# A change to a kernel

A Trainium2 kernel in raw Bass. Each change is traced through the code before it is run; then its result is given, and at the end why.

## The inputs

From the reference program:

~~~python
D_MODEL = 1024
BATCH = 1
SEQ = 256
DEPTH = 1
CHUNK = 64
D_SSM = D_MODEL // 2
SSM_GROUP = 16
N_GROUPS = D_SSM // SSM_GROUP
STATE = 64
N_HEADS = 8
HEAD_DIM = 64
D_ATTN = N_HEADS * HEAD_DIM
D_IN = D_SSM + 3 * D_ATTN
D_FF = 4 * D_MODEL
Q_BLOCK = 128
EPS = 1e-6
DT_MIN = 1e-3
DT_MAX = 1e-1
DEPTH_2 = 2
MLA_HEADS = 8
MLA_NOPE = 64
MLA_ROPE = 32
MLA_V = 64
MLA_Q_RANK = 256
MLA_KV_RANK = 128
NSA_HEADS = 8
NSA_KV_HEADS = 2
NSA_HPG = NSA_HEADS // NSA_KV_HEADS
NSA_HD = 64
NSA_ROT = NSA_HD // 4
L_CMP = 32
S_CMP = 16
CMP_HIDDEN = 128
L_SLC = 64
N_SEL = 16
WINDOW = 512
ROPE_THETA = 500000.0
D_FF_2 = 2816
ALPHA = (2 * DEPTH_2) ** 0.25
BETA = (8 * DEPTH_2) ** -0.25
LN_EPS = 1e-5
RMS_EPS = 1e-6
NEG = -1e30
BIG = 1e30
SPLITS = (MLA_Q_RANK, MLA_KV_RANK, MLA_ROPE, NSA_HEADS * NSA_HD, 6 * NSA_KV_HEADS * NSA_HD, 3 * NSA_HEADS, D_MODEL, D_MODEL)
D_IN_2 = sum(SPLITS)
_drawn_inputs = setup_inputs
def setup_inputs(seed=0):
    out = dict(first_inputs(seed))
    for name, value in second_inputs(seed + 1).items():
        if name != "x":
            out[name + "_2"] = value
    return out
def setup_inputs(seed=0):
    import zlib
    import numpy as np
    out = dict(_drawn_inputs(seed))
    spreads = {}
    factors = {'norm_mix': 5.144,
     'A_re': 64.0,
     'A_im': 3.159,
     'log_dt': 3.368,
     'B_re': 4.492,
     'B_im': 4.495,
     'C_re': 4.512,
     'C_im': 4.514,
     'b_glu': 8.0,
     'b_gate': 8.0,
     'norm_mlp': 3.25,
     'norm_final': 2.691,
     'q_norm_g_2': 8.0,
     'kv_norm_g_2': 8.0,
     'cmp_pe_k_2': 8.0,
     'cmp_k_w1_2': 3.432,
     'cmp_k_b1_2': 37.444,
     'cmp_k_w2_2': 3.366,
     'cmp_pe_v_2': 6.732,
     'cmp_v_b1_2': 8.0}
    for name, (base, spread) in spreads.items():
        noise = np.random.default_rng([zlib.crc32(name.encode()), seed]).standard_normal(out[name].shape)
        drawn = base * np.exp(spread * noise) if base else spread * noise
        out[name] = __import__('jax').numpy.asarray(drawn.astype(out[name].dtype))
    for name, factor in factors.items():
        out[name] = (out[name] * factor).astype(out[name].dtype)
    return out
~~~

## The kernel

This version passes the check below. Parts that the changes do not touch are left out, as marked.

~~~python
from contextlib import ExitStack
import numpy as np
import concourse.bass as bass
from concourse import mybir
F32 = mybir.dt.float32
F32R = mybir.dt.float32r
BF16 = mybir.dt.bfloat16
ALU = mybir.AluOpType
ACT = mybir.ActivationFunctionType
AX = mybir.AxisListType
P = 128
T = 256
NTT = T // P
D = 1024
KD = D // P
DS = 512
KS = DS // P
HEADS = 8
# ... lines 19 to 33 left out
Q_RANK, KV_RANK, ROPE_M = 256, 128, 32
# ... lines 35 to 63 left out
SLABS1 = FF1 // (2 * P)
# ... lines 65 to 87 left out
def plan():
    slabs, used, last = [], [0, 0, 0], [1, 2]
    def oldest():
        return 3 - sum(last)
    def add(what, part, slot=None):
        if slot is None:
            slot = oldest()
        slabs.append((what, part, slot, used[slot]))
        used[slot] += 1
# ... lines 97 to 99 left out
    def mark(name):
        where[name] = len(slabs)
# ... lines 102 to 120 left out
    for i in range(1, SLABS1):
        add("ff1", i, s)
        add("ff2", i - 1, d)
    add("ff2", SLABS1 - 1)
# ... lines 125 to 160 left out
    return slabs, where
def hybrid_ssm_attention_kernel(nc, a, out):
    slabs, where = plan()
    for n, (_, _, slot, _u) in enumerate(slabs):
        assert n == 0 or slabs[n - 1][2] != slot
# ... lines 166 to 168 left out
    for what, part, slot, _u in slabs:
        total[slot] += num_loads(what, part)
        loads_so_far.append(total[slot])
    with ExitStack() as ctx:
# ... lines 173 to 176 left out
        banks = ctx.enter_context(nc.psum_tensor("bank", [P, 8, 512], F32))
        bank = [banks[:, i, :] for i in range(8)]
# ... lines 179 to 186 left out
        bh = sb("bh", [P, KD, T], F32R)
        bl = sb("bl", [P, KD, T], F32R)
# ... lines 189 to 193 left out
        hid = sb("hid", [P, 2, T])
# ... lines 195 to 208 left out
        earlier = sb("earlier", [P, P], BF16)
# ... lines 210 to 226 left out
        used = [sem(f"used{i}") for i in range(3)]
        dve_chain, act_chain, pool_chain = sem("dve_chain"), sem("act_chain"), sem("pool_chain")
        dve_n, act_n, pool_n = [0], [0], [0]
# ... lines 230 to 256 left out
        gate_half, gate_sum = sem("gate_half"), sem("gate_sum")
        up_half_out, up_sum = sem("up_half_out"), sem("up_sum")
        hid_ready = sem("hid_ready")
        tile_done, tile_half = sem("tile_done"), sem("tile_half")
        hid_step = sem("hid_step")
# ... lines 262 to 265 left out
        def chain(eng, count, s, ins):
            count[0] += 1
            ins.then_inc(s, 1)
            eng.wait_ge(s, count[0])
# ... lines 270 to 275 left out
        def slab_loads(what, part, slot):
# ... lines 277 to 299 left out
            if what == "in2":
# ... lines 301 to 303 left out
                if i == 1:
                    n1, n2 = KV_RANK + ROPE_M, 3 * HEADS
                    v = slab_view(raw, slot, KD, n1 + n2)
                    return [(v[:, :, 0:n1], cols(w, C_KV, n1)), (v[:, :, n1:], cols(w, C_GN, n2))]
# ... lines 308 to 335 left out
        def sp_slab(sp, n, part=None, more=0):
            what, p0, slot, u = slabs[n]
            part = p0 if part is None else part
            if not (isinstance(more, int) and u + more == 0):
                sp.wait_ge(split[slot], more + u)
            for dst, src in slab_loads(what, part, slot):
                sp.dma_start(dst, src).then_inc(raw_full[slot], 16)
        def slab_pieces(buf, n, halves):
            what, part, slot, _u = slabs[n]
# ... lines 345 to 350 left out
        def act_round(act, n, more=0):
            what, part, slot, u = slabs[n]
            act.wait_ge(raw_full[slot], more * 16 + 16 * loads_so_far[n])
            if not (isinstance(more, int) and u + more == 0):
                act.wait_ge(used[slot], more + u)
            for src, dst in zip(slab_pieces(raw, n, False), slab_pieces(wh, n, True)):
                ins = act.copy(dst, src)
            ins.then_inc(rounded[slot], 1)
        def dve_split(dve, n, more=0):
            what, part, slot, u = slabs[n]
            dve.wait_ge(rounded[slot], more + u + 1)
            for src, upper, dst in zip(slab_pieces(raw, n, False), slab_pieces(wh, n, True), slab_pieces(wl, n, True)):
                ins = dve.tensor_tensor(dst, src, upper.bitcast(F32), ALU.subtract)
            ins.then_inc(split[slot], 1)
        def act_round_half(act, n, j):
            _w, _p, slot, u = slabs[n]
            if j == 0:
                act.wait_ge(raw_full[slot], 16 * loads_so_far[n])
                act.wait_ge(used[slot], u)
            c = slice(j * SLAB // 2, (j + 1) * SLAB // 2)
            ins = act.copy(wh[:, slot, c], raw[:, slot, c])
            if j == 1:
                ins.then_inc(rounded[slot], 1)
        def dve_split_quarter(dve, n, j):
            _w, _p, slot, u = slabs[n]
            if j == 0:
                dve.wait_ge(rounded[slot], u + 1)
            words = slab_words(_w, _p)
            c = slice(j * words // 4, (j + 1) * words // 4)
            ins = dve.tensor_tensor(wl[:, slot, c], raw[:, slot, c], wh[:, slot, c].bitcast(F32), ALU.subtract)
            if j == 3:
                ins.then_inc(split[slot], 1)
        def pe_slab(pe, n, more=0):
            slot, u = slabs[n][2:]
            pe.wait_ge(split[slot], more + u + 1)
            return slot
        def mm3(pe, o, wa, wb, xa, xb, start, stop, swap=False):
            for n, (w, x) in enumerate(((wa, xa), (wa, xb), (wb, xa))):
                if swap:
                    w, x = x, w
                mm = pe.matmul(o, w, x, start=start and n == 0, stop=stop and n == 2, skip_group_check=True)
            return mm
        zeros_t = zero_w[:, :].rearrange("p (a c) -> p a c", a=1).to_broadcast([P, T // P, P])
        def zero_bank(pe, b):
            for c in range(2):
                mm = pe.matmul(bank[b][:, c * T:(c + 1) * T], zero_w[:, :], zeros_t, start=c == 0, stop=True,
                               skip_group_check=True)
            return mm
        def rows_part(pe, slot, b0, xh, xl, k0, tt, half):
            t = slice(tt * P, (tt + 1) * P)
            for k in range(2):
                mm = mm3(pe, two(bank[b0 + 2 * tt + half]), xh[:, k0 + k, t], xl[:, k0 + k, t],
                         feats(slab_view(wh, slot, 2, D)[:, k, :], half), feats(slab_view(wl, slot, 2, D)[:, k, :], half), False, False)
            return mm
        def rows_pe(pe, slot, b0, xh, xl, k0, j):
            for tt in range(NTT):
                pe.wait_ge(seeded, 2 * (j - 1) + tt + 1)
                for half in range(2):
                    mm = rows_part(pe, slot, b0, xh, xl, k0, tt, half)
            mm.then_inc(used[slot], 1)
        def rows_two(pe, b0, j, wait_a, wait_b):
            slot_a, *a = wait_a()
            for half in range(2):
                rows_part(pe, slot_a, b0, *a, 0, half)
            slot_b, *b = wait_b()
            for half in range(2):
                rows_part(pe, slot_b, b0, *b, 0, half).then_inc(tok_half, 1)
            for half in range(2):
                mm = rows_part(pe, slot_a, b0, *a, 1, half)
            mm.then_inc(used[slot_a], 1)
            rows_part(pe, slot_b, b0, *b, 1, 0).then_inc(tok_half, 1)
            if j < J_LAST:
                turn_half(pe, j, 0)
            rows_part(pe, slot_b, b0, *b, 1, 1).then_inc(used[slot_b], 1)
        def ffn_pe(pe, n0, iters, has_up, ih0, j):
            per = 3 if has_up else 2
            net = net_index(j)
            def up_half(n, more, b, by_tile=False, turn=None):
                slot = pe_slab(pe, n, more)
                def upper(f, k):
                    return pe.matmul(two(bank[b + f]), slab_view(wh, slot, KD, WCOLS)[:, k, f * P:(f + 1) * P],
                                     u_parts[:, k, :, :], start=k == 0, stop=False, skip_group_check=True)
                def lower(f, k):
                    return pe.matmul(bank[b + f][:, 0:T], slab_view(wl, slot, KD, WCOLS)[:, k, f * P:(f + 1) * P], uh[:, k, :],
                                     start=False, stop=k == KD - 1, skip_group_check=True)
                for f in range(2):
                    for k in range(KD):
                        upper(f, k)
                    for k in range(KD):
                        mm = lower(f, k)
                    if by_tile and f == 0:
                        mm.then_inc(tile_done, 1)
                    if turn is not None and f == 0:
                        turn_product(turn)
                mm.then_inc(used[slot], 1)
            def turn_product(b):
                pe.wait_ge(hid_step, 2 * ih0 + 1)
                for f in range(2):
                    for tt in range(NTT):
                        mm = pe.matmul(bank[b][:, f * T + tt * P:f * T + (tt + 1) * P], hid[:, tt, f * P:(f + 1) * P],
                                       ident[:, :], is_transpose=True, start=f + tt == 0, stop=True, skip_group_check=True)
                mm.then_inc(hid_turned, 1)
            def gate(n, more=0, i=None, b=4, turn=None):
                if i is not None:
                    pe.wait_ge(gate_sum, i + (ih0 - net - 1))
                up_half(n, more, b, turn=turn)
            def down(n, i, more=0):
                slot = pe_slab(pe, n, more)
                pe.wait_ge(hid_ready, i + ih0 + 1)
                rows_pe(pe, slot, 0, hh, hl, 0, j)
            def last_hidden(n, i, xh, xl):
                slot = pe_slab(pe, n)
                pe.wait_ge(hid_ready, i + ih0 + 1)
                return slot, xh, xl, 0
            if not has_up:
                pe.wait_ge(res_copy_act, 2)
            first_tokens(pe, n0, 4, j - 1)
            n1 = n0 + (2 if has_up else 1)
            if has_up:
                first_tokens(pe, n0 + 1, 6)
                pe.wait_ge(ffn_act, ih0 - SLABS1 + 1)
                gate(n1, turn=7)
            else:
                pe.wait_ge(res_copy_act, 4)
                gate(n1, b=6, turn=5)
            down(n1 + 1, 0)
            if has_up:
                up_half(n1 + 2, 0, 6)
            with pe.Fori(2, iters - 1, 1) as i:
                gate(n1, i - 1, i)
                down(n1 + 1, i - 1, i - 1)
                if has_up:
                    up_half(n1 + 2, i - 1, 6)
            n1 += per * (iters - 2)
            gate(n1, 0, iters - 1)
            if has_up:
                up_half(n1 + 1, 0, 6, by_tile=True)
            rows_two(pe, 0, j, lambda: last_hidden(n1 + per - 1, iters - 2, hh, hl),
                     lambda: last_hidden(n1 + per, iters - 1, bh, bl))
        def ffn_split(eng, do, n0, iters, has_up, epilogue, opening, then=None):
# ... lines 491 to 498 stand in the diff
            def turn(i, more, at):
                step(at, "gate", i, more)
                step(at + 1, "down", i - 1, more)
                if has_up:
                    step(at + 2, "up", i, more)
            opening()
            with eng.Fori(2, iters - 2, 1) as i:
                turn(i, i - 1, n1)
            turn(iters - 2, 0, n1 + per * (iters - 3))
            last = n1 + per * (iters - 2)
            do(eng, last + 2)
            epilogue("gate", last, iters - 1, 0)
            if last + 3 < len(slabs):
                do(eng, last + 3)
            if then is not None:
                then("gate", iters - 1)
            if has_up:
                epilogue("up", last + 1, iters - 1, 0)
                if last + 4 < len(slabs):
                    do(eng, last + 4)
            epilogue("down", last + per - 1, iters - 2, 0)
            epilogue("down", last + per, iters - 1, 0)
        def net_index(j):
            return 0 if j == 2 else gated_net(j) + 1
        def gated_net(j):
            return 2 * ((j - 3) // 3) + (j - 3) % 3 // 2
        gate_z, up_z = gates[:, 0:2, :], gates[:, 2:4, :]
        def halves(b):
            return [banks[:, b:b + 2, h * T:(h + 1) * T] for h in range(2)]
        def seed(act, j, b0, scale, tt):
            if b0 == 4:
                act.wait_ge(bank_zero, (j - 1) // 3 + 1)
            else:
                act.wait_ge(norm_out, parts_count(j - 1, 1, 1))
            if j == 2:
                act.wait_ge(res_copy_act, 4)
            for half in range(2):
                ins = act.activation(two(bank[b0 + 2 * tt + half]), feats(res_tok[:, tt, :], half), ACT.Copy, scale=scale)
            ins.then_inc(seeded, 1)
        def ffn_act_engine(act, n0, iters, has_up, ih0, j, scale):
            net = net_index(j)
            def epilogue(what, n, i, more):
                if what == "down":
                    return
                slot, u = slabs[n][2:]
                if what == "up" and isinstance(i, int) and i == iters - 1:
                    act.wait_ge(tile_done, gated_net(j) + 1)
                    act.copy(up_z[:, 0, :], bank[6][:, T:2 * T]).then_inc(tile_half, 1)
                    act.wait_ge(used[slot], more + u + 1)
                    act.copy(up_z[:, 1, :], bank[7][:, T:2 * T]).then_inc(up_half_out, 1)
                    return
                act.wait_ge(used[slot], more + u + 1)
                if what == "up":
                    act.copy(up_z, halves(6)[1]).then_inc(up_half_out, 1)
                    return
                if not (isinstance(i, int) and i == 0):
                    act.wait_ge(hid_ready, i + ih0)
                b = 6 if isinstance(i, int) and i == 1 and not has_up else 4
                act.copy(gate_z, halves(b)[1]).then_inc(gate_half, 1)
            def silu(what, i):
                if what == "gate" and has_up:
                    act.wait_ge(gate_sum, i + (ih0 - net))
                    act.activation(act_out[:, :, :], gate_z, ACT.Silu).then_inc(ffn_act, 1)
            def first_step(n, function, s):
                wait_used(act, n)
                act.activation(act_out[:, :, :], two(bank[4]), function).then_inc(s, 1)
            def round_product(b):
                act.wait_ge(hid_turned, net + 1)
                act.copy(hh[:, :, :], two(bank[b])).then_inc(hid_step, 1)
            def opening_gated():
                act_round(act, n0 + 3)
                first_step(n0, ACT.Silu, ffn_act)
                act_round(act, n0 + 2)
                seed(act, j, 0, scale, 0)
                act_round(act, n0 + 4)
                round_product(7)
                epilogue("gate", n0 + 2, 1, 0)
                seed(act, j, 0, scale, 1)
                silu("gate", 1)
                act_round(act, n0 + 5)
                epilogue("up", n0 + 4, 1, 0)
                act_round(act, n0 + 6)
            def opening_plain():
                act_round(act, n0 + 2)
                first_step(n0, ACT.Relu, relu_done)
                for tt in range(NTT):
                    seed(act, j, 0, scale, tt)
                round_product(5)
                epilogue("gate", n0 + 1, 1, 0)
                act_round(act, n0 + 3)
                act_round(act, n0 + 4)
            ffn_split(act, act_round, n0, iters, has_up, epilogue, opening_gated if has_up else opening_plain, then=silu)
        def ffn_dve_engine(dve, n0, iters, has_up, ih0, j):
            net = net_index(j)
            def epilogue(what, n, i, more):
                if what == "gate":
                    dve.wait_ge(gate_half, i + (ih0 - net))
                    b = 6 if isinstance(i, int) and i == 1 and not has_up else 4
                    dve.tensor_tensor(gate_z, gate_z, halves(b)[0], ALU.add).then_inc(gate_sum, 1)
                    if has_up or not (isinstance(i, int) and i == iters - 1):
                        return
                if has_up and what == "down":
                    return
                if not has_up and what == "down":
                    i = i + 1
                    if isinstance(i, int) and i >= iters - 1:
                        return
                if has_up and isinstance(i, int) and i == iters - 1:
                    link = lambda ins: chain(dve, dve_n, dve_chain, ins)
                    dve.wait_ge(ffn_act, i + (ih0 - SLABS1 + 1))
                    dve.wait_ge(tile_half, gated_net(j) + 1)
                    link(dve.tensor_tensor(up_z[:, 0, :], up_z[:, 0, :], bank[6][:, 0:T], ALU.add))
                    link(dve.tensor_tensor(hid[:, 0, :], act_out[:, 0, :], up_z[:, 0, :], ALU.mult))
                    link(dve.tensor_copy(bh[:, 0, :], hid[:, 0, :]))
                    dve.tensor_tensor(bl[:, 0, :], hid[:, 0, :], bh[:, 0, :].bitcast(F32), ALU.subtract)
                    dve.wait_ge(up_half_out, i + (ih0 - SLABS1 + 1 - net))
                    dve.tensor_tensor(up_z[:, 1, :], up_z[:, 1, :], bank[7][:, 0:T], ALU.add).then_inc(up_sum, 1)
                    dve.wait_ge(up_sum, i + (ih0 - SLABS1 + 1 - net))
                    dve.tensor_tensor(hid[:, 1, :], act_out[:, 1, :], up_z[:, 1, :], ALU.mult).then_inc(hid_step, 1)
                    dve.wait_ge(hid_step, 2 * i + (2 * ih0 + 1))
                    dve.tensor_copy(bh[:, 1, :], hid[:, 1, :]).then_inc(hid_step, 1)
                    dve.wait_ge(hid_step, 2 * i + (2 * ih0 + 2))
                    dve.tensor_tensor(bl[:, 1, :], hid[:, 1, :], bh[:, 1, :].bitcast(F32), ALU.subtract).then_inc(hid_ready, 1)
                    return
                if has_up:
                    dve.wait_ge(up_half_out, i + (ih0 - SLABS1 + 1 - net))
                    dve.tensor_tensor(up_z, up_z, halves(6)[0], ALU.add).then_inc(up_sum, 1)
                    dve.wait_ge(up_sum, i + (ih0 - SLABS1 + 1 - net))
                    dve.wait_ge(ffn_act, i + (ih0 - SLABS1 + 1))
                    dve.tensor_tensor(hid[:, :, :], act_out[:, :, :], up_z, ALU.mult).then_inc(hid_step, 1)
                else:
                    if what == "down":
                        slot, u = slabs[n][2:]
                        dve.wait_ge(used[slot], more + u + 1)
                    dve.wait_ge(gate_sum, i + (ih0 - net))
                    dve.scalar_tensor_tensor(out=hid[:, :, :], in0=gate_z, scalar=0.0, in1=gate_z,
                                             op0=ALU.max, op1=ALU.mult).then_inc(hid_step, 1)
                dve.wait_ge(hid_step, 2 * i + (2 * ih0 + 1))
                last = isinstance(i, int) and i == iters - 1
                xh, xl = (bh[:, 0:2, :], bl[:, 0:2, :]) if last else (hh[:, :, :], hl[:, :, :])
                dve.tensor_copy(xh, hid[:, :, :]).then_inc(hid_step, 1)
                dve.wait_ge(hid_step, 2 * i + (2 * ih0 + 2))
                dve.tensor_tensor(xl, hid[:, :, :], xh.bitcast(F32), ALU.subtract).then_inc(hid_ready, 1)
            def lower_product(b):
                dve.wait_ge(hid_step, 2 * ih0 + 2)
                dve.tensor_tensor(hl[:, :, :], two(bank[b]), hh[:, :, :].bitcast(F32), ALU.subtract).then_inc(hid_ready, 1)
            def opening_gated():
                dve_split(dve, n0 + 3)
                dve_split(dve, n0 + 2)
                wait_used(dve, n0 + 1)
                dve.wait_ge(ffn_act, ih0 - SLABS1 + 1)
                dve.tensor_tensor(hid[:, :, :], act_out[:, :, :], two(bank[6]), ALU.mult).then_inc(hid_step, 1)
                lower_product(7)
                dve_split(dve, n0 + 4)
                epilogue("gate", n0 + 2, 1, 0)
                dve_split(dve, n0 + 5)
                epilogue("up", n0 + 4, 1, 0)
                dve_split(dve, n0 + 6)
            def opening_plain():
                dve.wait_ge(relu_done, 1)
                dve.tensor_tensor(hid[:, :, :], act_out[:, :, :], act_out[:, :, :], ALU.mult).then_inc(hid_step, 1)
                dve_split(dve, n0 + 2)
                lower_product(5)
                epilogue("gate", n0 + 1, 1, 0)
                dve_split(dve, n0 + 3)
                epilogue("down", n0 + 2, 0, 0)
                dve_split(dve, n0 + 4)
            ffn_split(dve, dve_split, n0, iters, has_up, epilogue, opening_gated if has_up else opening_plain)
        BIG = ["mix1", "mlp1", "final1"] + [(w, l) for l in range(LAYERS) for w in ("fa", "mix", "fb")]
        BIG = {name: j for j, name in enumerate(BIG)}
        res_tok = res[:, :, :].rearrange("p k t -> p (k t)").rearrange("p (a d) -> p a d", a=NTT)
        y_tok = sq[:, :, :].rearrange("p k t -> p (k t)").rearrange("p (a d) -> p a d", a=NTT)
        gain_t, bias_t = (tmp[:, :, :].rearrange("p k t -> p (k t)")[:, i * D:(i + 1) * D] for i in range(2))
        def feats(x, half):
            return x[:, half * 512:(half + 1) * 512].rearrange("p (a c) -> p a c", a=2)
        def z_sums(j, tt, half):
            return bank[Z_BANK[j] + 2 * tt + half]
        def turned_tile(k):
            b = START_BANKS[k // 4]
            return banks[:, b:b + 2, (k % 4) * P:(k % 4 + 1) * P]
        def scaled_tile(k):
            return tmp[:, k % 4, :]
        def by_half(tile):
            return tile.rearrange("p (a t) -> p a t", a=NTT)
        Z_BANK = {j: 4 if j in (1, 4, 7) else 0 for j in range(1, 9)}
        START_BANKS = (6, 2)
        LAST_SLAB = [None, where["out1"] + 3, where["ffn1"] + 2 * SLABS1 - 1]
        for l in range(LAYERS):
            LAST_SLAB += [where[("fa", l)] + 3 * SLABS2 - 1, where[("out2", l)] + 3, where[("fb", l)] + 3 * SLABS2 - 1]
        def out_count(j, tt, half):
            return 4 * (j - 1) + 2 * tt + half + 1
        def parts_count(j, tt, half):
            return KD + out_count(j, tt, half)
        def turn_half(pe, j, tt):
# ... lines 693 to 699 left out
        def big_act(act, j, next_round, eps):
            def round_half(tt):
                c = slice(tt * P, (tt + 1) * P)
                for half in range(2):
                    act.wait_ge(turned, 2 + out_count(j, tt, half))
                    act.copy(uh[:, 4 * half:4 * half + 4, c],
                             bank[2 * tt + half].rearrange("p (k t) -> p k t", k=4)).then_inc(norm_h, 1)
            act.activation(affine[:, 0, 1:2], quarter[:, 1:2], ACT.Sqrt)
            for tt in range(NTT):
# ... lines 709 to 713 left out
                if j == 1:
                    for half in range(2):
                        act.wait_ge(tok_out, out_count(j, tt, half))
                        act.copy(res_tok[:, tt, half * 512:(half + 1) * 512], z_sums(j, tt, half)).then_inc(res_copy_act, 1)
# ... lines 718 to 726 left out
        def big_stats(dve, j, rms, tt):
            link = lambda ins: chain(dve, dve_n, dve_chain, ins)
# ... lines 729 to 735 left out
        def big_out(dve, j, rms, tt):
            link = lambda ins: chain(dve, dve_n, dve_chain, ins)
            if not rms:
                dve.wait_ge(tok_stats, 2 * j + tt + 1)
            for half in range(2):
                c = slice(half * 512, (half + 1) * 512)
                if not rms:
                    link(dve.scalar_tensor_tensor(out=y_tok[:, tt, c], in0=z_sums(j, tt, half), scalar=moments[:, tt, 0:1],
                                                  in1=gain_t[:, c], op0=ALU.subtract, op1=ALU.mult))
# ... lines 745 to 754 left out
        def big_lower(dve, j, tt):
            c = slice(tt * P, (tt + 1) * P)
            for half in range(2):
                k = slice(4 * half, 4 * half + 4)
                dve.wait_ge(norm_h, out_count(j, tt, half))
                dve.tensor_tensor(ul[:, k, c], bank[2 * tt + half].rearrange("p (k t) -> p k t", k=4),
                                  uh[:, k, c].bitcast(F32), ALU.subtract).then_inc(norm_out, 1)
# ... lines 762 to 771 left out
        def start_parts(dve):
            for k in range(KD):
                dve.wait_ge(norm_v, k + 1)
                v = scaled_tile(k)
                chain(dve, dve_n, dve_chain, dve.tensor_copy(uh[:, k, :], v))
                dve.tensor_tensor(ul[:, k, :], v, uh[:, k, :].bitcast(F32), ALU.subtract).then_inc(norm_out, 1)
# ... lines 778 to 802 left out
        def norm_act(act, idx, tb, kt, scale, y, o_h, meanwhile=None):
# ... lines 804 to 807 left out
            for k in range(kt):
                act.wait_ge(scaled, tb + k + 1)
                act.copy(o_h(k), y(k)).then_inc(small_h, 1)
        def norm_dve(dve, idx, tb, kt, gain, y, o_h, o_l):
            dve.wait_ge(root_done, idx + 1)
            chain(dve, dve_n, dve_chain, dve.reciprocal(rstd[:, :], rstd[:, :]))
            for k in range(kt + 2):
# ... lines 815 to 817 left out
                if k >= 2:
                    dve.wait_ge(small_h, tb + k - 1)
                    dve.tensor_tensor(o_l(k - 2), y(k - 2), o_h(k - 2).bitcast(F32), ALU.subtract).then_inc(small_out, 1)
# ... lines 821 to 837 left out
        c_nat = [flat(hid).rearrange("p (i a s) -> p i a s", i=4, a=2), flat(stat).rearrange("p (i a s) -> p i a s", i=4, a=2)]
# ... lines 839 to 864 left out
        def used_by(n):
            return slabs[n][2], slabs[n][3] + 1
        def wait_used(eng, n):
            slot, c = used_by(n)
            eng.wait_ge(used[slot], c)
        def lin_pe(pe, n, b, ready=None, kt=KD, c=WCOLS, tiles=2, xa=tile_u, xb=tile_l, inc=True):
# ... lines 871 to 881 left out
            if inc:
                mm.then_inc(used[slot], 1)
            return mm
        def first_tokens(pe, n, b, j=None):
# ... lines 886 to 896 left out
            mm.then_inc(used[slot], 1)
        def lin_quarter(pe, n, b, j):
            slot = slabs[n][2]
# ... lines 900 to 905 left out
            if j == 3:
                mm.then_inc(used[slot], 1)
        def lin_tokens(pe, n, b, c0, width, c, kt=KD, at=0, xa=uh, xb=ul):
            slot = slabs[n][2]
# ... lines 910 to 937 left out
        def b1_sp(sp):
# ... lines 939 to 959 left out
            with sp.Fori(1, SLABS1, 1) as i:
# ... lines 961 to 964 left out
            sp_slab(sp, n0 + 2 * SLABS1 - 1)
        def pool_consts(pool):
            def link(ins):
                chain(pool, pool_n, pool_chain, ins)
# ... lines 969 to 1003 left out
        def start_vectors(eng, names):
            for name in names:
# ... lines 1006 to 1011 left out
                eng.dma_start(rows_in[r0:r0 + src.shape[0], 0:P], src).then_inc(vec_in, 16)
# ... lines 1013 to 1026 left out
        def b1_dve_start(dve):
            link = lambda ins: chain(dve, dve_n, dve_chain, ins)
# ... lines 1029 to 1050 left out
            dve.tensor_tensor(wl[:, 0, c], raw[:, 0, c], wh[:, 0, c].bitcast(F32), ALU.subtract)
# ... lines 1052 to 1054 left out
        def b1_dve_params(dve):
            link = lambda ins: chain(dve, dve_n, dve_chain, ins)
# ... lines 1057 to 1062 left out
            link(dve.tensor_scalar(col(WHOLE), col(TURNS), ROUND, ROUND, ALU.add, ALU.subtract))
            dve.tensor_tensor(col(FRAC), col(TURNS), col(WHOLE), ALU.subtract).then_inc(prep_dve, 1)
        def b1_dve_factors(dve):
            link = lambda ins: chain(dve, dve_n, dve_chain, ins)
# ... lines 1067 to 1070 left out
            link(dve.tensor_scalar(col(ARE), col(ARE), 1.0, None, ALU.subtract))
# ... lines 1072 to 1082 left out
            TT(col(FIM), col(FIM), col(CT), ALU.subtract)
            TT(col(FIM), col(FIM), col(INV), ALU.mult)
        def b1_dve_inputs(dve):
            link = lambda ins: chain(dve, dve_n, dve_chain, ins)
# ... lines 1087 to 1092 left out
            TT(b_bar[0], b_bar[0], t0, ALU.subtract)
# ... lines 1094 to 1096 left out
        def b1_act_diag(act):
            act.wait_ge(zeroed, len(b_diag + c_t) + 1)
            act.wait_ge(b_bar_in, 1)
            for i in range(2):
                for g in range(2):
                    act.copy(b_diag[i][64 * g:64 * g + 64, :, 16 * g:16 * g + 16],
# ... lines 1103 to 1139 left out
        def dve_phase(dve, i):
            c, s = phase(i, 0), phase(i, 1)
            dve.wait_ge(ph_in, i + 1)
            chain(dve, dve_n, dve_chain, dve.tensor_scalar(c, s, ROUND, ROUND, ALU.add, ALU.subtract))
            dve.tensor_tensor(s, s, c, ALU.subtract).then_inc(ph_ready, 1)
        def act_phase(act, i):
            c, s = phase(i, 0), phase(i, 1)
            act.wait_ge(ph_ready, i + 1)
            chain(act, act_n, act_chain, act.activation(c, s, ACT.Abs))
            chain(act, act_n, act_chain, act.activation(s, s, ACT.Sin, scale=2 * PI))
# ... lines 1150 to 1176 left out
        def dve_state(dve, s):
            i, j = s // 4, s % 4
            link = lambda ins: chain(dve, dve_n, dve_chain, ins)
# ... lines 1180 to 1187 left out
            dve.tensor_tensor(hid[:, :, :], two(bank[s % 2]), sin2, ALU.mult).then_inc(bu_free, 1)
            dve.wait_ge(bu_free, s + 1)
            dve.tensor_tensor(stat[:, 0, :], act_out[:, 0, :], hid[:, 1, :], ALU.add)
            link(dve.tensor_tensor(stat[:, 1, :], act_out[:, 1, :], hid[:, 0, :], ALU.subtract))
# ... lines 1192 to 1240 left out
        def act_softplus(act, h):
            link = lambda ins: chain(act, act_n, act_chain, ins)
# ... lines 1243 to 1255 left out
        def act_o(act, j):
            act.wait_ge(av_done, 2 * j + 2)
            act.copy(bh[:, KS + j, :], bank[6][:, 0:T]).then_inc(o_half, 1)
        def dve_o(dve, j):
            dve.wait_ge(o_half, j + 1)
            dve.tensor_tensor(bl[:, KS + j, :], bank[6][:, 0:T], bh[:, KS + j, :].bitcast(F32), ALU.subtract).then_inc(o_taken, 1)
        def pe_slab1(pe, g, half=None):
            n, b = N_IN1 + g, 4 + g % 2
            slot = slabs[n][2]
# ... lines 1265 to 1279 left out
            if half != 0:
                mm.then_inc(used[slot], 1)
        def b1_pe(pe):
# ... lines 1283 to 1364 left out
            upper = lambda off: ((lambda k: bh[:, off + k, :]), (lambda k: bl[:, off + k, :]))
# ... lines 1366 to 1380 left out
            ffn_pe(pe, N_FFN1, SLABS1, False, 0, 2)
        def pe_up(pe, n0, r, ready_b, ready_a, free_banks):
            for q in range(4):
# ... lines 1384 to 1391 left out
                lin_pe(pe, n0 + q, 2 * (q % 2), None, KS, 512, 4,
                       lambda k, off=off: bh[:, off + k, :], lambda k, off=off: bl[:, off + k, :])
# ... lines 1394 to 1401 left out
        def act_up(act, n0, r, q):
            p = q // 2
            if q % 2:
                for f in range(2):
                    k = 4 * p + 2 * f
                    act.wait_ge(merged_sum, 4 * r + 2 * p + f + 1)
                    act.copy(uh[:, k:k + 2, :], merged[:, k:k + 2, :]).then_inc(merged_h, 1)
# ... lines 1409 to 1415 left out
        def dve_merge(dve, r, p, read):
# ... lines 1417 to 1420 left out
            for f, k in enumerate(two_tiles):
                dve.wait_ge(merged_h, 4 * r + 2 * p + f + 1)
                dve.tensor_tensor(ul[:, k, :], merged[:, k, :], uh[:, k, :].bitcast(F32), ALU.subtract).then_inc(merged_l, 1)
# ... lines 1424 to 1428 left out
        def act_evict(act, g):
            wait_used(act, N_IN1 + g)
            b = bank[4 + g % 2]
            if g < 2:
                act.copy(us[:, 2 * g:2 * g + 2, :], two(b)).then_inc(lin_free[g % 2], 1)
# ... lines 1434 to 1442 left out
        def b1_act(act):
            link = lambda ins: chain(act, act_n, act_chain, ins)
# ... lines 1445 to 1457 left out
            for half in range(2):
                c = slice(half * SLAB // 2, (half + 1) * SLAB // 2)
                act.copy(wh[:, 0, c], raw[:, 0, c]).then_inc((first_half, rounded[0])[half], 1)
# ... lines 1461 to 1538 left out
            for i in range(2):
                link(act.activation(us[:, 2 * i:2 * i + 2, :], us[:, 2 * i:2 * i + 2, :], ACT.Gelu_apprx_tanh))
                act.copy(bh[:, 2 * i:2 * i + 2, :], us[:, 2 * i:2 * i + 2, :]).then_inc(gelu_h, 1)
# ... lines 1542 to 1549 left out
            for i in range(2):
                act.wait_ge(glu_y, i + 1)
                act.copy(bh[:, 2 * i:2 * i + 2, :], us[:, 2 * i:2 * i + 2, :]).then_inc(glu_h, 1)
# ... lines 1553 to 1562 left out
            ffn_act_engine(act, N_FFN1, SLABS1, False, 0, 2, 0.5)
            big_act(act, 2, N_FFN1 + 2 * SLABS1 + 1, 1)
        def b1_dve(dve):
            link = lambda ins: chain(dve, dve_n, dve_chain, ins)
# ... lines 1567 to 1569 left out
            dve.tensor_tensor(wl[:, 0, c], raw[:, 0, c], wh[:, 0, c].bitcast(F32), ALU.subtract).then_inc(split[0], 1)
# ... lines 1571 to 1621 left out
            for i in range(2):
                dve.wait_ge(gelu_h, i + 1)
                dve.tensor_tensor(bl[:, 2 * i:2 * i + 2, :], us[:, 2 * i:2 * i + 2, :], bh[:, 2 * i:2 * i + 2, :].bitcast(F32),
                                  ALU.subtract).then_inc(gelu_l, 1)
# ... lines 1626 to 1634 left out
            for i in range(2):
                dve.wait_ge(glu_h, i + 1)
                dve.tensor_tensor(bl[:, 2 * i:2 * i + 2, :], us[:, 2 * i:2 * i + 2, :], bh[:, 2 * i:2 * i + 2, :].bitcast(F32),
                                  ALU.subtract).then_inc(glu_l, 1)
# ... lines 1639 to 1650 left out
            ffn_dve_engine(dve, N_FFN1, SLABS1, False, 0, 2)
            big_dve(dve, 2, True, N_FFN1 + 2 * SLABS1 + 1)
# ... lines 1653 to 1675 left out
        probs = [flat(hid)[:, 0:ATT], flat(act_out)[:, 0:ATT], late[:, 0:ATT], late[:, ATT:2 * ATT]]
        probs_t = [flat(stat)[:, 0:ATT], small[:, 768:768 + ATT], late[:, 2 * ATT:3 * ATT], late[:, 3 * ATT:4 * ATT]]
        p_cmp_t = small[0:N_CMP, 1344:3392]
        x_f = [flat(act_out)[:, 0:480], flat(hid)[:, 0:480]]
        x_halves = [[flat(t_)[:, 512 * i:512 * i + 480] for t_ in (bh, bl)] for i in range(2)]
# ... lines 1681 to 1783 left out
        def b2_pe(pe, l):
            nj = BIG[("fa", l)]
            ffn_pe(pe, where[("fa", l)], SLABS2, True, SLABS1 + 2 * l * SLABS2, nj)
            n0 = where[("in2", l)]
            first_tokens(pe, n0, 5, nj)
            for i in range(6):
# ... lines 1790 to 1797 left out
                slot = slabs[n][2]
                if i != 1:
                    lin_pe(pe, n, b)
                else:
# ... lines 1802 to 1809 left out
                    mm.then_inc(used[slot], 1)
# ... lines 1811 to 1834 left out
            mm.then_inc(used[slot], 1)
            pe_perm(pe, l, 3)
            pe.wait_ge(small_out, vt + 1)
            def cmp_hidden(i):
# ... lines 1839 to 1845 left out
                mm.then_inc(used[slot], 1)
# ... lines 1847 to 1871 left out
            mm.then_inc(used[slot], 1)
# ... lines 1873 to 1933 left out
            ffn_pe(pe, where[("fb", l)], SLABS2, True, SLABS1 + (2 * l + 1) * SLABS2, nj + 2)
# ... lines 1935 to 1944 left out
        def act_turned(act, l, p, e):
# ... lines 1946 to 1949 left out
            act.copy(probs_t[2 * (p % 2) + e], bank[2 + e][:, 0:ATT]).then_inc(t_taken, 1)
        def group_ends(p):
            return p < HEADS // 2 or (p - HEADS // 2) % 2 == 1
        def act_blocks(act, l, i):
# ... lines 1954 to 1957 left out
            for par in range(2):
                for g in range(KVH):
                    for half in range(2):
                        ins = act.copy(o[64 * par:64 * par + 64, 8 * half:8 * half + 8, g, :],
# ... lines 1962 to 1966 left out
        def b2_act(act, l):
            link = lambda ins: chain(act, act_n, act_chain, ins)
            nj = BIG[("fa", l)]
            ffn_act_engine(act, where[("fa", l)], SLABS2, True, SLABS1 + 2 * l * SLABS2, nj, 2 * ALPHA)
# ... lines 1971 to 1974 left out
            act.copy(vsw, bank[5].rearrange("p (a w d) -> p a w d", a=NTT, w=2)).then_inc(v_read, 1)
            for i in range(6):
# ... lines 1977 to 1985 left out
                if i == 0:
                    act.copy(cq, two(b)).then_inc(norm_in, 2)
                    idx, tb = norms[("q", l)]
                    norm_squares(act, tb, 2, lambda k: cq[:, k, :])
                elif i == 1:
                    act.copy(ckv, b[:, 0:T]).then_inc(norm_in, 1)
                    act.activation(gn_f, b[32:56, T:2 * T], ACT.Tanh, scale=0.5).then_inc(gn_in, 1)
                    act.copy(kpe, b[0:ROPE_M, T:2 * T]).then_inc(lin2[1], 1)
# ... lines 1994 to 2001 left out
                elif i == 4:
                    act.copy(rope_raw[r % 2][:, 0, :], b[:, 0:T])
                    act.copy(vc, b[:, T:2 * T]).then_inc(lin2[0], 2)
                else:
                    act.copy(rope_raw[r % 2], two(b)).then_inc(lin2[1], 1)
# ... lines 2007 to 2014 left out
            for i in range(2):
# ... lines 2016 to 2018 left out
                act.copy(ctok[i], bank[6 + i][0:2 * N_CMP, 0:P]).then_inc(ctok_in, 1)
            act_round(act, where[("ukv", l)] + 2)
            act.wait_ge(tok_done, l + 1)
            for tt in range(NTT):
                act.copy(vm[:, tt, :], bank[4 + tt][:, :]).then_inc(lin2[tt], 1)
# ... lines 2024 to 2028 left out
            for b in range(4):
                act.copy(km[0:HD, 2 * b:2 * b + 2, :], two(bank[b])[0:HD]).then_inc(km_k, 1)
# ... lines 2031 to 2035 left out
            for s in range(NP + 2):
# ... lines 2037 to 2046 left out
                if s >= 2 and group_ends(s - 2):
                    act.wait_ge(o_done, NU * l + 2 * (s - 1))
                    act.copy(bh[:, out_group(s - 2), :], bank[6][:, 0:T]).then_inc(o2_half, 1)
# ... lines 2050 to 2058 left out
            ffn_act_engine(act, where[("fb", l)], SLABS2, True, SLABS1 + (2 * l + 1) * SLABS2, nj + 2, 2 * ALPHA)
# ... lines 2060 to 2067 left out
        def dve_rope(dve, l, r):
            n = NROPE * l + r
            w = 1 if r == 2 else 2
            link = lambda ins: chain(dve, dve_n, dve_chain, ins)
# ... lines 2072 to 2084 left out
        def dve_weigh(dve, l, p, e):
            link = lambda ins: chain(dve, dve_n, dve_chain, ins)
# ... lines 2087 to 2097 left out
        def b2_dve(dve, l):
            link = lambda ins: chain(dve, dve_n, dve_chain, ins)
            TT = lambda o, x, y, op: link(dve.tensor_tensor(o, x, y, op))
            nj = BIG[("fa", l)]
            ffn_dve_engine(dve, where[("fa", l)], SLABS2, True, SLABS1 + 2 * l * SLABS2, nj)
# ... lines 2103 to 2105 left out
            for i in range(7):
# ... lines 2107 to 2121 left out
                if i >= 5:
# ... lines 2123 to 2128 left out
                    dve.tensor_tensor(x_halves[c][1], x_f[c], x_halves[c][0].bitcast(F32), ALU.subtract).then_inc(x_l, 1)
# ... lines 2130 to 2166 left out
            dve.tensor_tensor(s3, s3, bc3(c_sums[:, 0, :]), ALU.subtract).then_inc(cs_shift, 1)
# ... lines 2168 to 2174 left out
            for s in range(NP + 2):
# ... lines 2176 to 2187 left out
                if s >= 2 and group_ends(s - 2):
                    dve.wait_ge(o2_half, 8 * l + out_group(s - 2) + 1)
                    dve.tensor_tensor(bl[:, out_group(s - 2), :], bank[6][:, 0:T], bh[:, out_group(s - 2), :].bitcast(F32),
                                      ALU.subtract).then_inc(o2_taken, 1)
# ... lines 2192 to 2200 left out
            ffn_dve_engine(dve, where[("fb", l)], SLABS2, True, SLABS1 + (2 * l + 1) * SLABS2, nj + 2)
# ... lines 2202 to 2204 left out
        def dve_output(dve):
            link = lambda ins: chain(dve, dve_n, dve_chain, ins)
            dve.wait_ge(gain_in, gains_loaded(J_LAST))
            for tt in range(NTT):
# ... lines 2209 to 2211 left out
                for half in range(2):
                    dve.scalar_tensor_tensor(out=feats(y_tok[:, tt, :], half), in0=two(z_sums(J_LAST, tt, half)),
                                             scalar=moments[:, tt, 0:1], in1=feats(gain_t, half), op0=ALU.subtract, op1=ALU.mult)
# ... lines 2215 to 2275 left out
~~~

## The check

Each version is built for the chip and then run in the instruction-level simulator with its race detector on. The run must end, and the outputs must be finite and agree with the reference within bounds. A version can fail by a data race, a semaphore race, a deadlock, NaN or inf, wrong values, a read of memory that it has not written, or a refusal by the build. The simulator fills memory that was never written with NaN and refuses most reads of bytes that still belong to an earlier tile.

## Change 1, to the kernel above

~~~diff
--- before.py
+++ after.py
@@ -491,8 +491,10 @@
             per = 3 if has_up else 2
             n1 = n0 + per - 1
             def step(n, what, i, more=0):
+                if has_up:
+                    do(eng, n + 2, more)
                 epilogue(what, n, i, more)
-                if n + 2 < len(slabs):
+                if not has_up:
                     do(eng, n + 2, more)
                 if then is not None:
                     then(what, i)
~~~

### Trace

1. The diff has one hunk, in `step` of `ffn_split`, used by both ACT (`do`=`act_round`) and DVE (`do`=`dve_split`).
 - Added before the epilogue: `if has_up: do(eng, n + 2, more)`. It touches `raw`, `wh`, `wl` and semaphores `raw_full`, `used`, `rounded`, `split`.
 - After the epilogue, the guard `if n + 2 < len(slabs)` becomes `if not has_up`. Plain nets keep their order. No shape, bank or count changes.

2. Does losing the guard index past `slabs`? For gated nets the last `turn` starts at `n1 + per*(iters-3)`; its third step asks for n+2 = n1+3(iters-2)+1 = `last + 1`. `epilogue("up", last + 1, ...)` uses that slab, so it exists. Plain: the highest n is `last-1`, so n+2 = `last+1`, used by `epilogue("down", last + per - 1, ...)`. Closed.

3. Are slabs still handled once each, in order? `opening_gated` ends with n0+6, n1 = n0+2, iters = 2816/256 = 11. Loop i=2, more=1: effective n = n0+5, 6, 7, so n0+7, 8, 9 are prepared. Middle i=5: n0+14, 15, 16 prepare n0+16, 17, 18. Last Fori trip is i=8; then `turn(9, 0, n1+24)` takes n = n0+26, 27, 28 and prepares n0+28, 29, 30, with `do(eng, last + 2)` next at n0+31. No gap.

4. Which slot does n+2 occupy? Every gated `do` adds `more` once to `u`, so each slot must be used once per trip of three slabs; the previous holder of n+2's slot is then n-1. The planner's gated lines are left out, but these counts fix it. `act.wait_ge(used[slot], more + u)` therefore asks for PE's end of n-1, not of n. SP's load asks for the split of n-1, already queued by then. Other SP waits are left out.

5. Can ACT now block PE? First trip: ACT rounds n0+7, needing `used` from n0+4 (up 1), which the opening's up epilogue already awaited. Then `epilogue("gate", n0+5)` and `silu`. Next n0+8 needs n0+5, already met. Then n0+9 needs n0+6 (down 1). PE's `down` waits `hid_ready` from up 1, done in DVE's opening, and on `seeded`, both seeds being issued in the opening. PE never needs the epilogue of n to finish n-1: gate i needs `gate_sum` of i-1, down i-1 needs `hid_ready` of i-1, both from steps before n-1.

6. Can ACT and DVE block each other? DVE step n waits `rounded` for n+2, which ACT now issues before its epilogue of n. ACT reaches that after `silu` of an earlier step, whose `gate_sum` comes from DVE's earlier epilogue. ACT's gate epilogue waits `hid_ready, i + ih0`, incremented in DVE's previous up step, preceding DVE's split. In the up step DVE splits first, then waits `up_half_out`; ACT has rounded n+2 before that copy. No cycle. In the final turn, rounding n0+30 needs only down at n0+27, whose `hid_ready` comes from the earlier up step.

7. Do weight buffers race? `wh` is overwritten after `used` of n-1; PE's use follows `split`, so DVE's old reads of `wh` are behind that chain. `wl` is written after `rounded`, itself after that `used` wait. `raw` is read after `raw_full`. Each is carried by semaphores inside `do`, not by the epilogue that used to precede it.

8. Did an epilogue lean on the old position of `do`? ACT's `silu` now directly follows the copy into `gate_z`, but it waits `gate_sum`, which DVE raises after `gate_half`. DVE's `up_z` add to multiply has `up_sum`; `hid` to `xh` and `xl` have `hid_step`. The Trainium skill's Vector page says the pipeline drain alone does not make a same-engine read safe; these waits do. `up_z` rewriting by ACT follows `hid_ready` in the gate epilogue.

9. PSUM and `hh`/`hl`: PE's gate rewrites banks 4 and 5 after `gate_sum`; up rewrites 6 and 7 after down's `hid_ready`. The moved `do` touches no PSUM. DVE rewrites `hh`/`hl` for i after `up_half_out`, which follows PE's up i and therefore down i-1. Gated down epilogues return at once.

10. No fault found. The riskiest access is ACT's earlier overwrite of `wh` for n+2 while PE may be in n; `act.wait_ge(used[slot], more + u)` closes it, with three slots in rotation. The change should only shift work earlier, with identical arithmetic. Remaining doubt: unseen SP waits. Forecast: it passes.

Verdict before the run: it passes the check (chance of passing: 93 in 100).

### Result

The version failed with a data race.

~~~text
PsumBankConflict: PSUM bank conflict (core 0): PE WRITE(bank) and the earlier Activation READ(bank) both use PSUM bank 6, partitions 0-31, and nothing orders them: the earlier instruction is Activation instruction #309 and engine PE is only synchronized with Activation instructions through #308.
Prior Instruction I-1142 : ACT TensorCopy wait:S[used0]>=34 out=[dt.float32@gates_set+512:[[4096, 128], [1, 512]]] in=[dt.float32@bank_set+3328:[[4096, 128], [512, 2], [1, 256]]]  update:S[up_half_out]++1
Current Instruction I-6656 :  PE Matmult wait:S[split0]>=35 out=[dt.float32@bank_set+3072:[[4096, 128], [1, 512]]] in=[dt.float32r@u_parts_set:[[4096, 128], [1, 512]], dt.float32r@wh_set:[[6144, 128], [1, 128]]] start_tensor_calc=True stop_tensor_calc=False tile_size=(128, 128) tile_position=(0, 0) 
~~~

## Why change 1 failed

Another version passed the same check. Against the failing version (the hunks that bear on the fault; 4 others are left out):

~~~diff
--- before.py
+++ after.py
@@ -482,8 +482,9 @@
                 if has_up:
                     up_half(n1 + 2, i - 1, 6)
             n1 += per * (iters - 2)
-            gate(n1, 0, iters - 1)
+            gate(n1, 0, iters - 1, by_tile=not has_up)
             if has_up:
+                pe.wait_ge(up_sum, iters - 1 + (ih0 - SLABS1 - net))
                 up_half(n1 + 1, 0, 6, by_tile=True)
             rows_two(pe, 0, j, lambda: last_hidden(n1 + per - 1, iters - 2, hh, hl),
                      lambda: last_hidden(n1 + per, iters - 1, bh, bl))
~~~

In a gated net's tail, PE runs `gate(n1, 0, iters - 1)` and then `up_half(n1 + 1, 0, 6, by_tile=True)`, with no `down` between. The gate waits for `gate_sum` of the previous gate and for its own slab's `split`, both raised before the up epilogue of `iters - 2`, so bank 6's previous readers are unordered unless `split` for slab `last + 1` orders them.

In the passing kernel it did: at step `last - 1`, ACT's copy `act.copy(up_z, halves(6)[1])` and DVE's add preceded `do(last + 1)`, hence `rounded` and `split`. The change puts `do` first, so PE passes `split0>=35` while ACT's read, issued after `used0>=34`, may be pending. Synchronisation reaches ACT #308; the copy is #309. The message prints no loop index, so this trip is the likely pair: its unsplit two-bank read fits, and Fori trips have `down` between.

The repair adds `pe.wait_ge(up_sum, iters - 1 + (ih0 - SLABS1 - net))`. DVE's own wait at i = iters-2 gives the same value. `up_sum` follows `up_half_out` and DVE's read, so this cures both orders.

The deciding rule, in the message and the Trainium skill's PSUM page: two engines on one bank and quadrant must be ordered. An overlap on a chip raises `PSUM_COLLISION` with wrong reads, and PE also overwrites the columns being read. No chip was run.

The trace in hindsight. Step 9 went wrong: "up rewrites 6 and 7 after down's `hid_ready`". That is the Fori order. The printed tail puts `gate(n1, 0, iters - 1)` directly before `up_half(n1 + 1, 0, 6, by_tile=True)` and leaves the last two downs to `rows_two`; reading `ffn_pe` to its end would have shown that only `split` ordered that write. Its "The moved `do` touches no PSUM" missed that `do` carried the order of PSUM reads through `rounded` and `split`. Step 7 likewise checked only the weight buffers, and step 8 asked only what the epilogue drew from the old position.

Step 9's "therefore down i-1" still holds for every rewrite of `hh`/`hl` in DVE's gated up epilogue: the tail's up has no such down before it, but there the last `hid` goes to `bh`/`bl`.

Step 4's claim that the previous holder is n-1 does not carry to the tail: `used0>=34` and `split0>=35` are consecutive uses of slot 0, likely by `last - 1` and `last + 1`. Step 6's "needs only down at n0+27" and, for that slab, step 7's "after `used` of n-1" are then likely false too; `used` comes from PE's up at n0+28, which still makes no cycle.

To carry over. When a buffer refill is moved ahead of an epilogue, check which PSUM reads its ready semaphore used to publish to PE. Repeat that for the peeled last trip, where PE's order differs from the loop's.
